# A change to a kernel

A Trainium2 kernel in Tile. Each change is traced through the code before it is run; then its result is given, and at the end why.

## The inputs

From the reference program:

~~~python
D_MODEL = 1024
BATCH = 1
SEQ = 256
DEPTH = 2
GRID_W = 64
CTX_LEN = 256
EPS = 1e-6
ROPE_THETA = 10000.0
Q_BLOCK = 128
LRU_WIDTH = 512
LRU_BLOCKS = 8
LRU_BLOCK = LRU_WIDTH // LRU_BLOCKS
CONV_W = 4
LRU_C = 8.0
MLA_HEADS = 8
MLA_Q_RANK = 256
MLA_KV_RANK = 128
MLA_NOPE = 64
MLA_ROPE = 32
MLA_V = 64
MLA_SCALE = (MLA_NOPE + MLA_ROPE) ** -0.5
GQA_HEADS = 8
GQA_KV_HEADS = 2
GQA_GROUP = GQA_HEADS // GQA_KV_HEADS
GQA_DIM = 64
GQA_SCALE = GQA_DIM ** -0.5
N_BRANCH = 3
BRANCH_W = 512
N_GROUPS = 4
EXPERTS_PER_GROUP = 8
N_EXPERTS = N_GROUPS * EXPERTS_PER_GROUP
TOP_K = 2
D_EXPERT = 256
KV_SIZES = (LRU_WIDTH, MLA_KV_RANK, MLA_ROPE, GQA_KV_HEADS * GQA_DIM, GQA_KV_HEADS * GQA_DIM)
Q_SIZES = (LRU_WIDTH, MLA_Q_RANK, GQA_HEADS * GQA_DIM, N_BRANCH * D_MODEL)
KV_SIDE = LRU_WIDTH + MLA_KV_RANK + MLA_ROPE + 2 * GQA_KV_HEADS * GQA_DIM
D_IN = KV_SIDE + LRU_WIDTH + MLA_Q_RANK + GQA_HEADS * GQA_DIM + N_BRANCH * D_MODEL
~~~

The reference program's inputs, by name, type and shape:

~~~text
x: float32 [1, 256, 1024]
c: float32 [1, 1024]
ctx: float32 [1, 256, 1024]
c_ctx: float32 [1024]
w_mod: float32 [2, 1024, 6144]
b_mod: float32 [2, 6144]
g_mix: float32 [2, 1024]
g_ffn: float32 [2, 1024]
w_in: float32 [2, 1024, 5280]
conv_w: float32 [2, 4, 512]
conv_b: float32 [2, 512]
lru_wa: float32 [2, 2, 8, 64, 64]
lru_ba: float32 [2, 2, 512]
lru_wi: float32 [2, 2, 8, 64, 64]
lru_bi: float32 [2, 2, 512]
lru_lambda: float32 [2, 2, 512]
mla_gq: float32 [2, 256]
mla_wuq: float32 [2, 256, 768]
mla_gkv: float32 [2, 128]
mla_wukv: float32 [2, 128, 1024]
gqa_gq: float32 [2, 64]
gqa_gk: float32 [2, 64]
w_branch: float32 [2, 3, 512, 1024]
w_out: float32 [2, 1024, 1024]
moe_wg: float32 [2, 1024, 4]
moe_bg: float32 [2, 4]
moe_we: float32 [2, 1024, 32]
moe_be: float32 [2, 32]
moe_w1: float32 [2, 32, 1024, 256]
moe_w3: float32 [2, 32, 1024, 256]
moe_w2: float32 [2, 32, 256, 1024]
g_final: float32 [1024]
~~~

## The kernel

This version passes the check below. Parts that the changes do not touch are left out, as marked.

~~~python
import math
import numpy as np
import concourse.bass as bass
import concourse.tile as tile
from concourse import mybir
F32 = mybir.dt.float32
F32R = mybir.dt.float32r
BF16 = mybir.dt.bfloat16
I32 = mybir.dt.int32
AF = mybir.ActivationFunctionType
ALU = mybir.AluOpType
AX = mybir.AxisListType.X
PSUM = bass.MemoryType.PSUM
D, SEQ, CTX, DEPTH = 1024, 256, 256, 2
EPS = 1e-6
CAP = 64
NE = 32
W_BLOCKS = [(0, 256), (256, 256), (512, 160), (672, 256), (928, 256), (1184, 256),
            (1440, 256), (1696, 256), (1952, 256)] + [(2208 + 256 * i, 256) for i in range(12)]
W_OFF = {}
_o = 0
for _c, _n in W_BLOCKS:
    W_OFF[_c] = (_o, _n)
    _o += 8 * _n
CI, CPM, CPG, CON, COH, CTR, CRT, CIO, CSL = 0, 128, 256, 384, 416, 448, 576, 1600, 1856
NC = 1872 + 32
SGM, SGF, SCW, SCB, SBA, SBI, SLM, SGQ, SGKV, SHQ, SHK, SBM, SBR, SWR = (
    0, 8, 16, 32, 36, 44, 52, 60, 62, 63, 64, 65, 113, 114)
NS = 114 + 8 * 36
class Net:
    def __init__(self, tc, ap, dbg=None):
        self.tc, self.nc, self.ap, self.dbg = tc, tc.nc, ap, dbg or {}
        self.fallback, self.nw, self.nc2 = True, 4, 49
    def ps(self, tag, shape=(128, 512), dt=F32, name=None):
        return self.pp.tile(list(shape), dt, tag=tag, name=name or "ps_" + tag)
    def c2(self, shape=(128, 512), dt=F32, name="c2"):
        return self.mx.tile(list(shape), dt, tag="c2", name=name)
    def c8(self, shape=(128, 4, 512), dt=F32, name="c8"):
        return self.mx.tile(list(shape), dt, tag="c8", name=name)
    def tiny(self, shape, dt=F32, name="ty"):
        return self.ty.tile(list(shape), dt, name=name)
    def dump(self, name, ap):
        if name in self.dbg:
            self.nc.sync.dma_start(self.dbg[name], ap)
    def mark(self, name, ins):
        if hasattr(self, "marks"):
            self.marks.append((name, ins.ins.name))
    def dumpi(self, name, i, ap):
        if name in self.dbg:
            self.nc.sync.dma_start(self.dbg[name][:, i, :], ap)
    def wblock(self, src, shape):
        t = self.wp.tile([128, 2048], F32, tag="w", name="wblk")
        n = int(np.prod(shape))
        v = t[:, :n]
        if len(shape) == 2:
            v = v.rearrange("p (a b) -> p a b", b=shape[1])
        self.nc.sync.dma_start(v, src)
        return v
    def win(self, l, c):
        off, n = W_OFF[c]
        return self.wblock(self.ap["w_in"][l, :, off:off + 8 * n].rearrange("p (k c) -> p k c", c=n), (8, n))
    def rsqrt(self, out, ms, shape):
        v = self.nc.vector
        y, t = out, self.tiny(shape, name="nt")
        v.tensor_scalar(y.bitcast(I32), ms.bitcast(I32), -0.5, 1597463007.0, op0=ALU.mult, op1=ALU.add)
        for _ in range(3):
            v.tensor_tensor(t, y, y, op=ALU.mult)
            v.scalar_tensor_tensor(t, t, -0.5, ms, op0=ALU.mult, op1=ALU.mult)
            v.scalar_tensor_tensor(y, t, 1.5, y, op0=ALU.add, op1=ALU.mult)
    def bcast_rows(self, ps, cols):
        for t, c in enumerate(cols):
            self.nc.tensor.transpose(ps[:, 128 * t:128 * t + 128], c, self.ident)
    def stat(self, p, j, off, T):
        sq = self.sqp.tile([128, 512], F32, tag="sq", name="sq")
        self.nc.scalar.activation(sq[:, :T], self.xT[:, j, off:off + T], AF.Square)
        q = j % 4
        self.nc.tensor.matmul(p[32 * q:32 * q + 32, :T], self.ones32, sq[:, :T], start=j < 4, stop=j >= 4)
    def rstd(self, p, T):
        nc, TT = self.nc, T // 128
        rows = self.sqp.tile([128, 512], F32, tag="rows", name="rows")
        nc.vector.tensor_copy(rows[:, :T], p[:, :T])
        pc = self.ps("t", (128, 4, 128))
        for t in range(TT):
            nc.tensor.transpose(pc[:, t, :], rows[:, 128 * t:128 * t + 128], self.ident)
        ss = self.tiny([128, TT], name="ss")
        nc.vector.reduce_sum(ss, pc[:, :TT, :].rearrange("p t (c r) -> p t c r", r=32)[:, :, :, 0], axis=AX)
        ms = self.tiny([128, TT], name="ms")
        nc.vector.tensor_scalar(ms, ss, 1.0 / D, EPS, op0=ALU.mult, op1=ALU.add)
        r = self.tiny([128, TT], name="rs")
        self.rsqrt(r, ms, [128, TT])
        return r
    def rstd_b(self, r, T):
        pb = self.ps("m")
        self.bcast_rows(pb, [r[:, t:t + 1].to_broadcast([128, 128]) for t in range(T // 128)])
        return pb
    def x_rstd(self, off, T):
        p = self.ps("m")
        for j in range(8):
            self.stat(p, j, off, T)
        return self.rstd_b(self.rstd(p, T), T)
    def norm_h(self, pb, off, T, G, SH, j, out):
        nc = self.nc
        xh = self.sqp.tile([128, 512], F32, tag="sq", name="xh")
        nc.vector.tensor_tensor(xh[:, :T], self.xT[:, j, off:off + T], pb[:, :T], op=ALU.mult)
        for s in range(T // 256):
            r = 1 - s if T == 512 else 0
            c = slice(256 * s, 256 * s + 256)
            nc.scalar.activation(out[:, c], xh[:, c], AF.Identity, bias=SH[:, j, r:r + 1], scale=G[:, j, r:r + 1])
    def split(self, src, hi, lo, eng=None):
        self.nc.scalar.activation(hi, src, AF.Copy)
        (eng or self.nc.vector).tensor_tensor(lo, src, hi.bitcast(F32), op=ALU.subtract)
    def wsplit(self, w, c0, nk, m=128, eng=None):
        t = self.mx.tile([128, 2, 8, 128], F32R, tag="sp", name="spl")
        hi, lo = t[:, 0, :nk, :m], t[:, 1, :nk, :m]
        self.split(w[:, :nk, c0:c0 + m], hi, lo, eng)
        return hi, lo
    def dense(self, p, w, x, cs, first=True, last=True, mark=None):
        hi, lo = w
        nk = len(x)
        for k in range(nk):
            xh, xl = x[k]
            i = self.nc.tensor.matmul(p, hi[:, k, :], xh[:, cs], start=first and k == 0, stop=False)
            if k == 0 and mark:
                self.mark(mark, i)
            self.nc.tensor.matmul(p, hi[:, k, :], xl[:, cs], start=False, stop=False)
            self.nc.tensor.matmul(p, lo[:, k, :], xh[:, cs], start=False, stop=last and k == nk - 1)
    def c2r(self, name="c2r"):
        return self.mx.tile([128, 512], F32R, tag="c2", name=name)
    def mod_steps(self, l, b):
        st = {}
        def step(k):
            if k == 0:
                st["p"] = self.ps("m")
            p = st["p"]
            w = self.wblock(self.ap["w_mod"][l, 128 * k:128 * k + 128, 2048 * b:2048 * b + 2048], (2048,))
            for c in range(4):
                self.nc.tensor.matmul(p[32 * c:32 * c + 32, :], self.csil[:, k, :], w[:, 512 * c:512 * c + 512],
                                      start=k == 0, stop=k == 7)
            if k == 7:
                self.mod_end(l, b, p)
        return [lambda k=k: step(k) for k in range(8)]
    def mod_end(self, l, b, p):
        nc = self.nc
        m = self.sqp.tile([128, 512], F32, tag="rows", name="mrow")
# ... lines 145 to 176 left out
    def gain(self, sc, g):
        for r in range(2):
            self.nc.vector.scalar_tensor_tensor(sc[:, :, r], sc[:, :, r], 1.0, g, op0=ALU.add, op1=ALU.mult)
    def proj(self, tag, w, c0, m, cs, hT, mark=None):
        p = self.ps(tag)
        self.dense(p[:m, cs], self.wsplit(w, c0, 8, m), hT, cs, mark=mark)
        return p
    def mixer(self, l, stat):
# ... lines 185 to 188 left out
        lo, Tq = (0, 512) if full else (256, 256)
        L, A = slice(lo, 512), slice(0, 512)
# ... lines 191 to 194 left out
        for j in range(8):
            f = self.c2(name="hf")
            self.norm_h(pb, 0, 512, M[:, 8:16, :], M[:, 0:8, :], j, f)
            hi, lw = self.c2r("hTh"), self.c2r("hTl")
            self.split(f, hi, lw, g if j % 2 else v)
            hT.append((hi, lw))
        bd = self.wblock(ap["lru_bd"][l].rearrange("p (a b) -> p a b", b=128), (16, 128))
        xc = []
        for i in range(4):
# ... lines 204 to 207 left out
            x = self.c2(name="xc")
# ... lines 209 to 216 left out
        wuq = self.mx.tile([128, 2, 768], F32, tag="wuq", name="wuq")
        nc.sync.dma_start(wuq, ap["mla_wuq"][l].rearrange("(k p) c -> p k c", p=128))
        wukv = self.mx.tile([128, 1024], F32, tag="wukv", name="wukv")
        nc.sync.dma_start(wukv, ap["mla_wukv"][l])
        sp = self.lru_sp[l]
        yr = []
        def lru(i2):
            T_, A_, G_ = {}, {}, {}
            for i in (2 * i2, 2 * i2 + 1):
                for d in range(2):
                    col = 4 * d + i
                    pr = self.ps("acc")
                    nc.tensor.matmul(pr, bd[:, (0 * 2 + d) * 4 + i, :], xc[i], start=True, stop=True)
                    pi = self.ps("acc")
                    nc.tensor.matmul(pi, bd[:, (1 * 2 + d) * 4 + i, :], xc[i], start=True, stop=True)
                    t, a, gg = self.c2(name="lt"), self.c2(name="la"), self.c2(name="lg")
                    c1 = slice(col, col + 1)
                    s.activation(t, pr, AF.Tanh, bias=self.hba[l][:, c1], scale=0.5)
                    s.activation(a, t, AF.Exp, bias=self.lru_sn[l][:, c1], scale=self.lru_sn[l][:, c1])
                    s.activation(t, t, AF.Tanh, bias=sp[:, c1], scale=sp[:, c1])
                    s.activation(gg, pi, AF.Tanh, bias=self.hbi[l][:, c1], scale=0.5)
                    v.scalar_tensor_tensor(gg, gg, 1.0, xc[i], op0=ALU.add, op1=ALU.mult)
                    T_[i, d], A_[i, d], G_[i, d] = t, a, gg
            for k, t in T_.items():
                s.activation(t, t, AF.Sqrt, scale=0.25)
            for i in (2 * i2, 2 * i2 + 1):
                for d in range(2):
                    t, a, gg = T_[i, d], A_[i, d], G_[i, d]
                    v.scalar_tensor_tensor(t, a, 1.0, t, op0=ALU.add, op1=ALU.mult)
                    g.tensor_tensor(gg, gg, t, op=ALU.mult)
                    h = t
                    if d == 0:
                        v.tensor_tensor_scan(h, a, gg, 0.0, op0=ALU.mult, op1=ALU.add)
                    else:
                        v.tensor_tensor_scan(h[:, 255::-1], a[:, 255::-1], gg[:, 255::-1], 0.0,
                                             op0=ALU.mult, op1=ALU.add)
                        v.tensor_tensor_scan(h[:, :255:-1], a[:, :255:-1], gg[:, :255:-1], h[:, 0:1],
                                             op0=ALU.mult, op1=ALU.add)
                y = self.c2(name="yr")
                g.tensor_tensor(y[:, L], T_[i, 0][:, L], T_[i, 1][:, L], op=ALU.add)
                yr.append(y)
        def sq_of(x, cs):
            q = self.sqp.tile([128, 512], F32, tag="sq", name="sqn")
            s.activation(q[:, cs], x[:, cs], AF.Square)
            return q
        def tok_major(rows, parts):
            pc = self.ps("t", (128, 4, 128))
            for t in range(4):
                n = parts(t)
                if n:
                    nc.tensor.transpose(pc[:, t, :n], rows[:n, 128 * t:128 * t + 128], self.ident[:n, :n])
            return pc
        def bc(cols, tt):
            pb = self.ps("m")
            for t in range(tt, 4):
                nc.tensor.transpose(pb[:, 128 * t:128 * t + 128], cols(t), self.ident)
            return pb
        def rope_in(x, n, perm, cs, sn):
            pr = self.ps("acc")
            nc.tensor.matmul(pr[:n, :256], perm[:n, :n], x[:n, 256:], start=True, stop=True)
            a = self.c2(name="ra")
            v.tensor_tensor(a[:n, :256], pr[:n, :256], sn[:n], op=ALU.mult)
            g.tensor_tensor(x[:n, 256:], x[:n, 256:], cs[:n], op=ALU.mult)
            g.tensor_tensor(x[:n, 256:], x[:n, 256:], a[:n, :256], op=ALU.add)
        w = self.win(l, 512)
        p = self.proj("acc", w, 0, 128, A, hT, "ckv")
        ckv = self.c2(name="ckv")
        v.tensor_copy(ckv, p)
        lru(0)
        p = self.proj("acc", w, 128, 32, A, hT)
        kr = self.c2(name="kr")
        v.tensor_copy(kr[:32], p[:32])
        w = self.win(l, 1440)
        cq = [self.c2(name="cq") for _ in range(2)]
# ... lines 291 to 300 left out
        rows = self.sqp.tile([128, 512], F32, tag="rows", name="rows")
# ... lines 302 to 319 left out
        for i in range(4):
# ... lines 321 to 323 left out
            a, x = self.c2(name="ga"), self.c2(name="gx")
            s.activation(x[:, L], p[:, L], AF.Copy)
            s.activation(a[:, L], p[:, L], AF.Square)
            g.tensor_scalar(a[:, L], a[:, L], 0.044715, 1.0, op0=ALU.mult, op1=ALU.add)
# ... lines 328 to 330 left out
            v.scalar_tensor_tensor(a[:, L], a[:, L], 0.5, yr[i][:, L], op0=ALU.mult, op1=ALU.mult)
            self.dumpi(f"yr{l}", i, a)
            hi, lw = self.c2r("y0h"), self.c2r("y0l")
            self.split(a[:, L], hi[:, L], lw[:, L])
            y0.append((hi, lw))
        V = [self.c2(name="V") for _ in range(4)]
        for t in range(4):
            p = self.ps("acc")
            nc.tensor.matmul(p, ckv[:, 128 * t:128 * t + 128], wukv[:, 512:], start=True, stop=True)
            s.activation(V[t], p, AF.Copy)
        qr = []
        for i in range(2):
            p = self.ps("acc")
            for k in range(2):
                nc.tensor.matmul(p[:, L], wuq[:, k, 512 + 128 * i:640 + 128 * i], cq[k][:, L],
                                 start=k == 0, stop=k == 1)
            q = self.c2(name="qr")
            v.tensor_copy(q[:, L], p[:, L])
            qr.append(q)
        for i in range(2):
            rope_in(qr[i], 128, self.permM, self.cosM, self.sinM)
        zT = [None] * 8
        zs = [None] * 8
        st = {}
        def merge(b, j, y):
            if j % 2 == 0:
                st["m"] = self.win(l, 2208 + 1024 * b + 128 * j)
            if j % 4 == 0:
                st["b"] = self.wblock(ap["w_branch"][l, b, :, 512 * (j // 4):512 * (j // 4) + 512]
                                      .rearrange("(k p) c -> p k c", p=128), (4, 512))
            pm = self.proj("acc", st["m"], 128 * (j % 2), 128, L, hT, f"mg{b}.{j}")
            gt = self.c2(name="gt")
            s.activation(gt[:, L], pm[:, L], AF.Tanh, scale=0.5)
            pp = self.ps("acc")
            self.dense(pp[:, L], self.wsplit(st["b"], 128 * (j % 4), 4), y, L)
            if b == 0:
                zT[j] = self.c2(name="zT")
                v.scalar_tensor_tensor(zT[j][:, L], gt[:, L], 1.0, pp[:, L], op0=ALU.add, op1=ALU.mult)
                return
            v.scalar_tensor_tensor(gt[:, L], gt[:, L], 1.0, pp[:, L], op0=ALU.add, op1=ALU.mult)
            g.tensor_tensor(zT[j][:, L], zT[j][:, L], gt[:, L], op=ALU.add)
            if b == 2:
                hi, lw = self.c2r("zh"), self.c2r("zl")
                self.split(zT[j][:, L], hi[:, L], lw[:, L])
                zs[j] = (hi, lw)
        def softmax(pS, n):
            nb = self.tiny([128, 1], name="nb")
            v.reduce_max(nb, pS[:, :n], axis=AX, negate=True)
            P = self.c2(name="P")
            sm_ = self.tiny([128, 1], name="sm")
            s.activation(P[:, :n], pS[:, :n], AF.Exp, bias=nb, accum_out=sm_)
            r = self.tiny([128, 1], name="r")
            v.reciprocal(r, sm_)
            v.tensor_scalar(P[:, :n], P[:, :n], r, None, op0=ALU.mult)
            return P
        def attend_head(kT, qT, vcols, po, half):
            for st in range(t0 // 2, 2):
                nk = 256 * (st + 1)
                Ps = []
                for qt in range(2):
                    pS = self.ps("s")
                    a = 256 * st + 128 * qt
                    nc.tensor.matmul(pS[:, :nk], qT[:, a:a + 128], kT[:, :nk], start=True, stop=True)
                    Ps.append(softmax(pS, nk))
                for c2 in range(nk // 256):
                    pt = self.ps("t", (128, 2, 256))
                    for cc in range(2):
                        for qt in range(2):
                            c = 2 * c2 + cc
                            nc.tensor.transpose(pt[:, cc, 128 * qt:128 * qt + 128], Ps[qt][:, 128 * c:128 * c + 128],
                                                self.ident)
                    PT = self.c2((128, 2, 256), name="PT")
                    s.activation(PT, pt, AF.Copy)
                    for cc in range(2):
                        c = 2 * c2 + cc
                        nc.tensor.matmul(po[64 * half:64 * half + 64, 256 * st:256 * st + 256], vcols(c), PT[:, cc, :],
                                         start=c == 0, stop=c == nk // 128 - 1)
        def y_split(po, nm, i):
            hi, lw = self.c2r("yh"), self.c2r("yl")
            self.split(po[:, L], hi[:, L], lw[:, L])
            return hi, lw
        mods = self.mod_steps(0, 1) + self.mod_steps(0, 2) if full else []
        steps = [(0, j) for j in range(8)]
        def fill(y, n, nm):
            for _ in range(n):
                b, j = steps.pop(0)
                merge(b, j, y)
                for _ in range(nm):
                    if mods:
                        mods.pop(0)()
        y1 = []
        for i in range(4):
            QT = [self.c2(name="QT") for _ in range(2)]
            KT = [self.c2(name="KT") for _ in range(2)]
            p = self.ps("acc")
            for k in range(2):
                nc.tensor.matmul(p[:, L], wuq[:, k, 128 * i:128 * i + 128], cq[k][:, L], start=k == 0, stop=k == 1)
            p2 = self.ps("acc")
            nc.tensor.matmul(p2, wukv[:, 128 * i:128 * i + 128], ckv, start=True, stop=True)
            for hh in range(2):
                s.activation(QT[hh][0:64, L], p[64 * hh:64 * hh + 64, L], AF.Copy)
                h4 = (2 * i + hh) % 4
                g.tensor_copy(QT[hh][64:96, L], qr[i // 2][32 * h4:32 * h4 + 32, L])
                v.tensor_copy(KT[hh][0:64, :], p2[64 * hh:64 * hh + 64, :])
                g.tensor_copy(KT[hh][64:96, :], kr[:32, :])
            po = self.ps("o")
            for hh in range(2):
                h = 2 * i + hh
                attend_head(KT[hh][:96], QT[hh][:96], lambda c: V[c][:, 64 * h:64 * h + 64], po, hh)
            y1.append(y_split(po, "ym", i))
            fill(y0, (2, 3, 2, 1)[i], 2)
        w = self.win(l, 672)
        p = self.proj("acc", w, 0, 128, A, hT, "gk")
        gk = self.c2(name="gk")
        v.tensor_copy(gk, p)
        p = self.proj("acc", w, 128, 128, A, hT)
        gvT = self.c2(name="gvT")
        v.tensor_copy(gvT, p)
        gq = [self.c2(name="gq") for _ in range(4)]
        for i in range(4):
# ... lines 451 to 459 left out
        rows = self.sqp.tile([128, 512], F32, tag="rows", name="rows")
# ... lines 461 to 467 left out
        rows = self.sqp.tile([128, 512], F32, tag="rows", name="rows")
# ... lines 469 to 475 left out
        def head_bc(c, tt):
            ex = self.c2((128, 4, 128), name="ex")
            g.tensor_copy(ex[:, tt:].rearrange("p t (a b) -> p t a b", b=64),
                          rs[:, tt:, c:c + 2, None].to_broadcast([128, 4 - tt, 2, 64]))
            return bc(lambda t: ex[:, t], tt)
        pb = head_bc(8, 0)
        v.scalar_tensor_tensor(gk, gk, sm[:, SHK:SHK + 1], pb, op0=ALU.mult, op1=ALU.mult)
        rope_in(gk, 128, self.permG, self.cosG, self.sinG)
        gkd = [self.c2(name="gkd") for _ in range(2)]
        for kv in range(2):
# ... lines 486 to 488 left out
        for t in range(4):
            nc.tensor.transpose(pv_[:, t, :], gvT[:, 128 * t:128 * t + 128], self.ident)
        gv = self.c2((128, 4, 128), name="gv")
        s.activation(gv, pv_, AF.Copy)
        for i in range(4):
            pb = head_bc(2 * i, t0)
# ... lines 495 to 501 left out
        y2 = []
        for i in range(4):
            po = self.ps("o")
            for hh in range(2):
                kv = i // 2
                attend_head(gkd[kv][64 * hh:64 * hh + 64], gq[i][64 * hh:64 * hh + 64],
                            lambda c: gv[:, c, 64 * kv:64 * kv + 64], po, hh)
            y2.append(y_split(po, "yg", i))
            fill(y1, 2, 2)
        steps += [(2, j) for j in range(8)]
        fill(y2, 8, 2)
        for m in mods:
            m()
# ... lines 515 to 517 left out
        def tail(j):
            self.stat(pst, j, x2, T2)
            for r in range(T2 // 256):
                nc.tensor.matmul(prt[:36, 256 * r:256 * r + 256], self.wrg[l][:, 1 - r if T2 == 512 else 0, j, :],
                                 self.xT[:, j, x2 + 256 * r:x2 + 256 * r + 256], start=j + r == 0, stop=j == 7,
                                 skip_group_check=True)
# ... lines 524 to 533 left out
    def residual(self, j, p, plo, T, xlo, G):
        for s in range(T // 256):
            x = self.xT[:, j, xlo + 256 * s:xlo + 256 * s + 256]
            r = 1 if xlo + 256 * s < 256 else 0
            self.nc.vector.scalar_tensor_tensor(x, p[:, plo + 256 * s:plo + 256 * s + 256], G[:, j, r:r + 1], x,
                                                op0=ALU.mult, op1=ALU.add)
    def route(self, l, p, rs, T):
        nc = self.nc
        v, s, g = nc.vector, nc.scalar, nc.gpsimd
        TT = T // 128
        lt = self.sqp.tile([128, 512], F32, tag="rows", name="lgT")
# ... lines 545 to 554 left out
        def b(x, n):
            return x[:, :, None].to_broadcast([128, TT, n])
        def io(n):
            return self.iota[:, None, :n].to_broadcast([128, TT, n])
        def first(eq, n, nm):
            cand = self.tiny([128, TT, n], name=nm + "c")
            v.scalar_tensor_tensor(cand, eq, -64.0, io(n), op0=ALU.mult, op1=ALU.add)
            i = self.tiny([128, TT], name=nm + "i")
            v.tensor_reduce(i, cand, axis=AX, op=ALU.min)
            oh = self.tiny([128, TT, n], name=nm + "o")
            v.tensor_tensor(oh, cand, b(i, n), op=ALU.is_equal)
            return i, oh
# ... lines 567 to 596 left out
        i2, _ = first(eq2, 8, "b")
        kp = self.mo.tile([128, 4, TT], F32, tag="kp", name="kp")
# ... lines 599 to 605 left out
        ek = self.mo.tile([128, 2, TT], F32, tag="ek", name="ek")
# ... lines 607 to 614 left out
        pr = self.ps("o", (128, 16, 32))
# ... lines 616 to 620 left out
        rk = self.mo.tile([128, 2, TT], F32, tag="rk", name="rk")
# ... lines 622 to 627 left out
        mci = self.mo.tile([128, 1], I32, tag="mci", name="mci")
        v.tensor_scalar(mci, mc, -0.498, None, op0=ALU.add)
        return kp, ek, rk, mci
    def keys(self, kp, ek, rk, T):
# ... lines 632 to 640 left out
        kr = self.mo.tile([128, 4, 512], F32, tag="krow", name="krow")
# ... lines 642 to 646 left out
    def experts(self, l, T, xlo, hh, kp, krow):
        nc = self.nc
        v, s, g = nc.vector, nc.scalar, nc.gpsimd
        TT = T // 128
        GF = self.modT[l][:, 40:48, :]
        ap = self.ap
        XG, W, H, CB, OB = {}, {}, {}, {}, {}
        def load(P):
            def blk(n, e, k):
                return self.wblock(ap[n][l, e].rearrange("(p k) f -> p k f", k=k), (k, 2048 // k))
            es = (2 * P, 2 * P + 1)
            W[P] = [[blk(n, e, k) for e in es] for n, k in (("moe_w1", 8), ("moe_w3", 8), ("moe_w2", 2))]
        def gather(q):
            kq = self.tiny([128, 2, TT], name="kq")
            v.tensor_scalar(kq, kp[:, 0:2, :], float(-256 * q), None, op0=ALU.add)
            G = self.mo.tile([128, 4, 256], F32R, tag="G", name="G", bufs=2)
# ... lines 663 to 666 left out
            xg = self.mo.tile([128, 8, 256], F32, tag="xg", name="xg", bufs=2)
            for j2 in range(4):
                p = self.ps("acc", (128, 2, 256))
# ... lines 670 to 679 left out
        def combiner(P):
            sid = self.sid[:, P:P + 1]
            Cp = self.mo.tile([128, 512], F32R, tag="C", name="C", bufs=4)
# ... lines 683 to 686 left out
            for k in range(2):
                junk = self.mo.tile([128, 512], F32, tag="junk", name="junk", bufs=1)
# ... lines 689 to 693 left out
        def up(P):
# ... lines 695 to 705 left out
            th = self.mo.tile([128, 256], F32, tag="th", name="th", bufs=2)
            s.activation(th, ph[:, 0, :], AF.Tanh, scale=0.5)
            v.scalar_tensor_tensor(th, th, 1.0, ph[:, 0, :], op0=ALU.add, op1=ALU.mult)
            he = self.mo.tile([128, 256], F32, tag="he", name="he", bufs=2)
            v.scalar_tensor_tensor(he, th, CB[P][1], ph[:, 1, :], op0=ALU.mult, op1=ALU.mult)
            H[P] = he
        def down(P):
# ... lines 713 to 717 left out
            hT = self.mo.tile([128, 2, 128], F32, tag="heT", name="heT", bufs=2)
            v.tensor_copy(hT, pt)
            ob = [self.mo.tile([128, 1024], F32R, tag="ob", name="ob", bufs=6) for _ in range(2)]
# ... lines 721 to 729 left out
        def combine(q):
            o = [OB.pop(2 * q), OB.pop(2 * q + 1)]
            c = [CB.pop(2 * q), CB.pop(2 * q + 1)]
            for j in range(8):
                p = self.ps("acc")
                n = 0
                for i in range(2):
                    for part in range(2):
                        nc.tensor.matmul(p[:, :T], o[i][part][:, 128 * j:128 * j + 128], c[i][0][:, :T],
                                         start=n == 0, stop=n == 3)
                        n += 1
                self.residual(j, p, 0, T, xlo, GF)
        for P in range(16):
# ... lines 743 to 758 left out
    def moe(self, l, pst, prt):
        nc, tc = self.nc, self.tc
        v, s = nc.vector, nc.scalar
        T = 512 if l == 0 else 256
        xlo = 512 - T
        TT = T // 128
        M = self.modT[l]
        rs = self.rstd(pst, T)
        kp, ek, rk, mci = self.route(l, prt, rs, T)
        pb = self.rstd_b(rs, T)
        hh = [self.mo.tile([128, TT, 8, 128], F32R, tag=f"hh{i}", name=f"hh{i}") for i in range(2)]
        for j4 in range(2):
            hb = [self.mo.tile([128, 2, 512], F32, tag="ob", name="hT2", bufs=6) for _ in range(2)]
            hT = [hb[j // 2][:, j % 2, :T] for j in range(4)]
            for j in range(4):
                self.norm_h(pb, xlo, T, M[:, 32:40, :], M[:, 24:32, :], 4 * j4 + j, hT[j])
            for t in range(TT):
                p = self.ps("acc", (128, 4, 16, 8))
                for jj in range(4):
                    nc.tensor.transpose(p[:, jj], hT[jj][:, 128 * t:128 * t + 128], self.ident)
                dst = [h[:, t, :, 64 * j4:64 * j4 + 64] for h in hh]
                self.split(p.rearrange("p j a k -> p k (j a)"), dst[0], dst[1])
        krow = self.keys(kp, ek, rk, T)
        self.experts(l, T, xlo, hh, kp, krow)
        if self.fallback:
            n = nc.values_load(mci[0:1, 0:1], min_val=0, max_val=8)
            with tc.If(n > 1):
                with tc.For_i(1, n, 1):
                    v.tensor_scalar(rk, rk, float(-CAP), None, op0=ALU.add)
                    krow2 = self.keys(kp, ek, rk, T)
                    self.experts(l, T, xlo, hh, kp, krow2)
    def build(self):
# ... lines 791 to 794 left out
        with es:
            cp = es.enter_context(tc.tile_pool(name="cp", bufs=1))
            self.ty = es.enter_context(tc.tile_pool(name="ty", bufs=2))
            self.sqp = es.enter_context(tc.tile_pool(name="sqp", bufs=2))
            self.wp = es.enter_context(tc.tile_pool(name="wp", bufs=self.nw))
            self.pp = es.enter_context(tc.tile_pool(name="pp", bufs=1, space=PSUM))
            _t = self.pp.tile
            nb = {"acc": 3, "s": 2, "t": 1, "o": 1, "m": 1}
            self.pp = type("PP", (), {"tile": staticmethod(lambda sh, dt, tag, name: _t(sh, dt, tag=tag, name=name, bufs=nb[tag]))})
            cst = cp.tile([128, NC], F32, name="cst")
            nc.scalar.dma_start(cst, ap["consts"])
            self.small = []
            for l in range(DEPTH):
                t = cp.tile([128, NS], F32, name=f"small{l}")
                nc.scalar.dma_start(t, ap["small"][l])
                self.small.append(t)
            cin = cp.tile([128, 24], F32, name="cin")
# ... lines 812 to 820 left out
            self.tri = cp.tile([128, 128], BF16, name="tri")
            v.tensor_copy(self.tri, cst[:, CTR:CTR + 128])
            self.onesb = cp.tile([128, 128], BF16, name="onesb")
            v.memset(self.onesb, 1.0)
            self.gfin = cin[:, 16:24]
            th = cp.tile([128, 16], F32, name="cth")
            s.activation(th, cin[:, 0:16], AF.Tanh, scale=0.5)
            v.scalar_tensor_tensor(th, th, 1.0, cin[:, 0:16], op0=ALU.add, op1=ALU.mult)
            self.csil = cp.tile([128, 8, 32], F32, name="csil")
# ... lines 830 to 832 left out
            self.modT = [cp.tile([128, 48, 2], F32, name=f"modT{l}") for l in range(DEPTH)]
            self.wrg = [cp.tile([128, 2 - l, 8, 36], F32, name=f"wrg{l}") for l in range(DEPTH)]
            self.rrow = [cp.tile([128, 2, 36], F32, name=f"rrow{l}") for l in range(DEPTH)]
# ... lines 836 to 838 left out
            self.xT = cp.tile([128, 8, 512], F32, name="xT")
            with tc.tile_pool(name="xin", bufs=1) as xp:
                xs = xp.tile([128, 4, 1024], F32, name="xs")
# ... lines 842 to 844 left out
                    p = self.ps("acc", (128, 4, 128))
# ... lines 846 to 850 left out
            for l in range(DEPTH):
                with tc.tile_pool(name="mx", bufs=1) as mx:
                    mt = mx.tile
                    nbm = {"c2": self.nc2, "sp": 2, "wuq": 1, "wukv": 1}
# ... lines 855 to 861 left out
                with tc.tile_pool(name="mo", bufs=1) as mo:
                    self.mo = mo
                    self.moe(l, pst, prt)
                self.dump(f"xe{l}", self.xT)
            with tc.tile_pool(name="fin", bufs=1) as fp:
                pb = self.x_rstd(256, 256)
                ot = fp.tile([128, 2, 1024], F32, name="ot")
                for j in range(8):
                    xn = fp.tile([128, 256], F32, tag="xn", name="xn", bufs=2)
                    v.scalar_tensor_tensor(xn, self.xT[:, j, 256:], self.gfin[:, j:j + 1], pb[:, :256],
                                           op0=ALU.mult, op1=ALU.mult)
                    p = self.ps("acc", (128, 2, 128))
# ... lines 874 to 878 left out
    def prep_cols(self, cp, l):
# ... lines 880 to 883 left out
        a = cp.tile([128, 8], F32, name=f"la{l}")
        v.tensor_scalar(a, lam, -1.0, None, op0=ALU.mult)
        v.tensor_tensor(a, a, lam, op=ALU.min)
        e = cp.tile([128, 8], F32, name=f"le{l}")
        s.activation(e, a, AF.Exp)
        d = cp.tile([128, 8], F32, name=f"ld{l}")
# ... lines 890 to 893 left out
        acc = cp.tile([128, 8], F32, name=f"lc{l}")
# ... lines 895 to 899 left out
        v.tensor_tensor(acc, acc, e, op=ALU.mult)
        m = cp.tile([128, 8], F32, name=f"lm{l}")
        v.tensor_scalar(m, lam, -1.0, 0.0, op0=ALU.mult, op1=ALU.max)
        v.scalar_tensor_tensor(acc, acc, 2.0, m, op0=ALU.mult, op1=ALU.add)
        sp = cp.tile([128, 8], F32, name=f"lsp{l}")
        v.tensor_scalar(sp, acc, 2.0, None, op0=ALU.mult)
        self.lru_sp.append(sp)
        sn = cp.tile([128, 8], F32, name=f"lsn{l}")
        v.tensor_scalar(sn, acc, -4.0, None, op0=ALU.mult)
        self.lru_sn.append(sn)
        hb = cp.tile([128, 16], F32, name=f"hb{l}")
# ... lines 911 to 913 left out
        gq = cp.tile([128, 3], F32, name=f"gqs{l}")
# ... lines 915 to 917 left out
def _rope(n, rot):
    f32 = np.float32
    rows = n // 64
    row = np.repeat(np.arange(rows), 64).astype(f32)
    col = np.tile(np.arange(64), rows).astype(f32)
    q = rot // 4
    fr = (f32(10000.0) ** (-np.arange(q, dtype=f32) / f32(q))).astype(f32)
    ang = np.concatenate([row[:, None] * fr, col[:, None] * fr], -1)
    return np.cos(ang).astype(f32), np.sin(ang).astype(f32)
# ... lines 927 to 941 left out
        cs, sn = _rope(SEQ, rot)
# ... lines 943 to 948 left out
def _cols(a):
    a = np.asarray(a)
    return a.reshape(-1, 128).T
def prepare(I):
    I = {k: np.asarray(a) for k, a in I.items()}
# ... lines 954 to 982 left out
        for gi, nm in enumerate(("lru_wa", "lru_wi")):
# ... lines 984 to 1001 left out
def kernel(**inputs):
    import concourse.bacc as _bacc
    from concourse.bass_utils import run_bass_kernel_spmd as _run
    ins = prepare(inputs)
    nc = _bacc.Bacc("TRN2", target_bir_lowering=False, num_devices=1)
    ap = {k: nc.dram_tensor(k, a.shape, mybir.dt.from_np(a.dtype), kind="ExternalInput").ap() for k, a in ins.items()}
    ap["out"] = nc.dram_tensor("out_0_dram", (1, SEQ, D), F32, kind="ExternalOutput").ap()
    with tile.TileContext(nc) as tc:
        net = Net(tc, ap)
        net.build()
    r = _run(nc, [ins], core_ids=[0])
    return r.results[0]["out_0_dram"]
~~~

## The check

Each version is built for the chip and then run in the instruction-level simulator with its race detector on. The run must end, and the outputs must be finite and agree with the reference within bounds. A version can fail by a data race, a semaphore race, a deadlock, NaN or inf, wrong values, a read of memory that it has not written, or a refusal by the build. The simulator fills memory that was never written with NaN and refuses most reads of bytes that still belong to an earlier tile. Tile gives a tile its slot at its first write; tiles of one tag take their slots in the order in which the code first writes them, while other ready work may be reordered; a deadlock over slots is found when the kernel is built. The race detector takes semaphore waits and drains, with what follows from them, as order. Queue order serves between TensorE's matmuls and transposes, except in the row-tile case below; on another engine it does not order a compute instruction's write after an earlier compute instruction's read, whatever the distance. It also counts as data races, when nothing orders them, two engines on one PSUM bank and 32-partition quadrant, reads included; two matmuls from different row tiles of one tiling mode into one bank and quadrant; and two Pool instructions in which different Q7 cores both read or both write the same 16 partitions, the cores being counted from each operand's start partition. A wait on an engine's compute instruction covers its earlier compute instructions. Most reads of SBUF or PSUM bytes last written under another tensor's name are refused, padding included.

## Change 1, to the kernel above

~~~diff
--- before.py
+++ after.py
@@ -30,13 +30,10 @@
 class Net:
     def __init__(self, tc, ap, dbg=None):
         self.tc, self.nc, self.ap, self.dbg = tc, tc.nc, ap, dbg or {}
-        self.fallback, self.nw, self.nc2 = True, 4, 49
+        self.fallback, self.nw, self.na = True, 3, 21
+        self.wcnt = self.nx = 0
     def ps(self, tag, shape=(128, 512), dt=F32, name=None):
         return self.pp.tile(list(shape), dt, tag=tag, name=name or "ps_" + tag)
-    def c2(self, shape=(128, 512), dt=F32, name="c2"):
-        return self.mx.tile(list(shape), dt, tag="c2", name=name)
-    def c8(self, shape=(128, 4, 512), dt=F32, name="c8"):
-        return self.mx.tile(list(shape), dt, tag="c8", name=name)
     def tiny(self, shape, dt=F32, name="ty"):
         return self.ty.tile(list(shape), dt, name=name)
     def dump(self, name, ap):
@@ -49,7 +46,12 @@
         if name in self.dbg:
             self.nc.sync.dma_start(self.dbg[name][:, i, :], ap)
     def wblock(self, src, shape):
-        t = self.wp.tile([128, 2048], F32, tag="w", name="wblk")
+        n = self.wcnt % (self.nw + self.nx)
+        self.wcnt += 1
+        if n < self.nw:
+            t = self.wp.tile([128, 2048], F32, tag="w", name="wblk")
+        else:
+            t = self.mo.tile([128, 2048], F32, tag="wx", name="wblk", bufs=self.nx)
         n = int(np.prod(shape))
         v = t[:, :n]
         if len(shape) == 2:
@@ -110,27 +112,29 @@
         self.nc.scalar.activation(hi, src, AF.Copy)
         (eng or self.nc.vector).tensor_tensor(lo, src, hi.bitcast(F32), op=ALU.subtract)
     def wsplit(self, w, c0, nk, m=128, eng=None):
-        t = self.mx.tile([128, 2, 8, 128], F32R, tag="sp", name="spl")
-        hi, lo = t[:, 0, :nk, :m], t[:, 1, :nk, :m]
-        self.split(w[:, :nk, c0:c0 + m], hi, lo, eng)
-        return hi, lo
+        parts = []
+        for k0 in range(0, nk, 4):
+            t = self.mx.tile([128, 2, 4, 128], F32R, tag="sp", name="spl")
+            hi, lo = t[:, 0, :, :m], t[:, 1, :, :m]
+            self.split(w[:, k0:k0 + 4, c0:c0 + m], hi, lo, eng)
+            parts += [(hi[:, k], lo[:, k]) for k in range(4)]
+        return parts
     def dense(self, p, w, x, cs, first=True, last=True, mark=None):
-        hi, lo = w
         nk = len(x)
         for k in range(nk):
-            xh, xl = x[k]
-            i = self.nc.tensor.matmul(p, hi[:, k, :], xh[:, cs], start=first and k == 0, stop=False)
+            (hi, lo), (xh, xl) = w[k], x[k]
+            i = self.nc.tensor.matmul(p, hi, xh[:, cs], start=first and k == 0, stop=False)
             if k == 0 and mark:
                 self.mark(mark, i)
-            self.nc.tensor.matmul(p, hi[:, k, :], xl[:, cs], start=False, stop=False)
-            self.nc.tensor.matmul(p, lo[:, k, :], xh[:, cs], start=False, stop=last and k == nk - 1)
-    def c2r(self, name="c2r"):
-        return self.mx.tile([128, 512], F32R, tag="c2", name=name)
+            self.nc.tensor.matmul(p, hi, xl[:, cs], start=False, stop=False)
+            self.nc.tensor.matmul(p, lo, xh[:, cs], start=False, stop=last and k == nk - 1)
+    def gr(self, tag, name, dt=F32, shape=(128, 512)):
+        return self.mx.tile(list(shape), dt, tag=tag, name=name)
     def mod_steps(self, l, b):
         st = {}
         def step(k):
             if k == 0:
-                st["p"] = self.ps("m")
+                st["p"] = self.ps("d")
             p = st["p"]
             w = self.wblock(self.ap["w_mod"][l, 128 * k:128 * k + 128, 2048 * b:2048 * b + 2048], (2048,))
             for c in range(4):
@@ -193,9 +197,9 @@
         pb = self.rstd_b(self.rstd(stat, 512), 512)
         hT = []
         for j in range(8):
-            f = self.c2(name="hf")
+            f = self.sqp.tile([128, 512], F32, tag="sq", name="hf")
             self.norm_h(pb, 0, 512, M[:, 8:16, :], M[:, 0:8, :], j, f)
-            hi, lw = self.c2r("hTh"), self.c2r("hTl")
+            hi, lw = self.gr("h", "hTh", F32R), self.gr("h", "hTl", F32R)
             self.split(f, hi, lw, g if j % 2 else v)
             hT.append((hi, lw))
         bd = self.wblock(ap["lru_bd"][l].rearrange("p (a b) -> p a b", b=128), (16, 128))
@@ -205,7 +209,7 @@
                 w = self.win(l, 128 * i)
             p = self.proj("acc", w, 128 * (i % 2), 128, A, hT, f"xr{i}")
             pv = p.rearrange("p (a b) -> p a b", b=256)
-            x = self.c2(name="xc")
+            x = self.gr("a", "xc")
             xv = x.rearrange("p (a b) -> p a b", b=256)
             cw = [sm[:, SCW + 4 * i + j:SCW + 4 * i + j + 1] for j in range(4)]
             s.activation(xv, pv, AF.Identity, bias=sm[:, SCB + i:SCB + i + 1], scale=cw[2])
@@ -225,11 +229,11 @@
             for i in (2 * i2, 2 * i2 + 1):
                 for d in range(2):
                     col = 4 * d + i
-                    pr = self.ps("acc")
+                    pr = self.ps("s")
                     nc.tensor.matmul(pr, bd[:, (0 * 2 + d) * 4 + i, :], xc[i], start=True, stop=True)
-                    pi = self.ps("acc")
+                    pi = self.ps("s")
                     nc.tensor.matmul(pi, bd[:, (1 * 2 + d) * 4 + i, :], xc[i], start=True, stop=True)
-                    t, a, gg = self.c2(name="lt"), self.c2(name="la"), self.c2(name="lg")
+                    t, a, gg = self.gr("a", "lt"), self.gr("a", "la"), self.gr("a", "lg")
                     c1 = slice(col, col + 1)
                     s.activation(t, pr, AF.Tanh, bias=self.hba[l][:, c1], scale=0.5)
                     s.activation(a, t, AF.Exp, bias=self.lru_sn[l][:, c1], scale=self.lru_sn[l][:, c1])
@@ -252,7 +256,7 @@
                                              op0=ALU.mult, op1=ALU.add)
                         v.tensor_tensor_scan(h[:, :255:-1], a[:, :255:-1], gg[:, :255:-1], h[:, 0:1],
                                              op0=ALU.mult, op1=ALU.add)
-                y = self.c2(name="yr")
+                y = self.gr("a", "yr")
                 g.tensor_tensor(y[:, L], T_[i, 0][:, L], T_[i, 1][:, L], op=ALU.add)
                 yr.append(y)
         def sq_of(x, cs):
@@ -272,22 +276,22 @@
                 nc.tensor.transpose(pb[:, 128 * t:128 * t + 128], cols(t), self.ident)
             return pb
         def rope_in(x, n, perm, cs, sn):
-            pr = self.ps("acc")
+            pr = self.ps("m")
             nc.tensor.matmul(pr[:n, :256], perm[:n, :n], x[:n, 256:], start=True, stop=True)
-            a = self.c2(name="ra")
+            a = self.gr("a", "ra")
             v.tensor_tensor(a[:n, :256], pr[:n, :256], sn[:n], op=ALU.mult)
             g.tensor_tensor(x[:n, 256:], x[:n, 256:], cs[:n], op=ALU.mult)
             g.tensor_tensor(x[:n, 256:], x[:n, 256:], a[:n, :256], op=ALU.add)
         w = self.win(l, 512)
         p = self.proj("acc", w, 0, 128, A, hT, "ckv")
-        ckv = self.c2(name="ckv")
+        ckv = self.gr("a", "ckv")
         v.tensor_copy(ckv, p)
         lru(0)
         p = self.proj("acc", w, 128, 32, A, hT)
-        kr = self.c2(name="kr")
+        kr = self.gr("a", "kr")
         v.tensor_copy(kr[:32], p[:32])
         w = self.win(l, 1440)
-        cq = [self.c2(name="cq") for _ in range(2)]
+        cq = [self.gr("a", "cq") for _ in range(2)]
         for i in range(2):
             p = self.proj("acc", w, 128 * i, 128, L, hT)
             v.tensor_copy(cq[i][:, L], p[:, L])
@@ -321,7 +325,7 @@
             if i % 2 == 0:
                 w = self.win(l, 928 + 128 * i)
             p = self.proj("acc", w, 128 * (i % 2), 128, L, hT)
-            a, x = self.c2(name="ga"), self.c2(name="gx")
+            a, x = self.gr("gt", "ga"), self.gr("gt", "gx")
             s.activation(x[:, L], p[:, L], AF.Copy)
             s.activation(a[:, L], p[:, L], AF.Square)
             g.tensor_scalar(a[:, L], a[:, L], 0.044715, 1.0, op0=ALU.mult, op1=ALU.add)
@@ -330,25 +334,9 @@
             v.scalar_tensor_tensor(a[:, L], a[:, L], 1.0, x[:, L], op0=ALU.add, op1=ALU.mult)
             v.scalar_tensor_tensor(a[:, L], a[:, L], 0.5, yr[i][:, L], op0=ALU.mult, op1=ALU.mult)
             self.dumpi(f"yr{l}", i, a)
-            hi, lw = self.c2r("y0h"), self.c2r("y0l")
+            hi, lw = self.gr("y", "yh", F32R), self.gr("y", "yl", F32R)
             self.split(a[:, L], hi[:, L], lw[:, L])
             y0.append((hi, lw))
-        V = [self.c2(name="V") for _ in range(4)]
-        for t in range(4):
-            p = self.ps("acc")
-            nc.tensor.matmul(p, ckv[:, 128 * t:128 * t + 128], wukv[:, 512:], start=True, stop=True)
-            s.activation(V[t], p, AF.Copy)
-        qr = []
-        for i in range(2):
-            p = self.ps("acc")
-            for k in range(2):
-                nc.tensor.matmul(p[:, L], wuq[:, k, 512 + 128 * i:640 + 128 * i], cq[k][:, L],
-                                 start=k == 0, stop=k == 1)
-            q = self.c2(name="qr")
-            v.tensor_copy(q[:, L], p[:, L])
-            qr.append(q)
-        for i in range(2):
-            rope_in(qr[i], 128, self.permM, self.cosM, self.sinM)
         zT = [None] * 8
         zs = [None] * 8
         st = {}
@@ -359,24 +347,24 @@
                 st["b"] = self.wblock(ap["w_branch"][l, b, :, 512 * (j // 4):512 * (j // 4) + 512]
                                       .rearrange("(k p) c -> p k c", p=128), (4, 512))
             pm = self.proj("acc", st["m"], 128 * (j % 2), 128, L, hT, f"mg{b}.{j}")
-            gt = self.c2(name="gt")
+            gt = self.gr("gt", "gt")
             s.activation(gt[:, L], pm[:, L], AF.Tanh, scale=0.5)
             pp = self.ps("acc")
             self.dense(pp[:, L], self.wsplit(st["b"], 128 * (j % 4), 4), y, L)
             if b == 0:
-                zT[j] = self.c2(name="zT")
+                zT[j] = self.gr("z", "zT")
                 v.scalar_tensor_tensor(zT[j][:, L], gt[:, L], 1.0, pp[:, L], op0=ALU.add, op1=ALU.mult)
                 return
             v.scalar_tensor_tensor(gt[:, L], gt[:, L], 1.0, pp[:, L], op0=ALU.add, op1=ALU.mult)
             g.tensor_tensor(zT[j][:, L], zT[j][:, L], gt[:, L], op=ALU.add)
             if b == 2:
-                hi, lw = self.c2r("zh"), self.c2r("zl")
+                hi, lw = self.gr("a", "zh", F32R), self.gr("a", "zl", F32R)
                 self.split(zT[j][:, L], hi[:, L], lw[:, L])
                 zs[j] = (hi, lw)
         def softmax(pS, n):
             nb = self.tiny([128, 1], name="nb")
             v.reduce_max(nb, pS[:, :n], axis=AX, negate=True)
-            P = self.c2(name="P")
+            P = self.gr("a", "P")
             sm_ = self.tiny([128, 1], name="sm")
             s.activation(P[:, :n], pS[:, :n], AF.Exp, bias=nb, accum_out=sm_)
             r = self.tiny([128, 1], name="r")
@@ -399,16 +387,24 @@
                             c = 2 * c2 + cc
                             nc.tensor.transpose(pt[:, cc, 128 * qt:128 * qt + 128], Ps[qt][:, 128 * c:128 * c + 128],
                                                 self.ident)
-                    PT = self.c2((128, 2, 256), name="PT")
+                    PT = self.gr("a", "PT", F32, (128, 2, 256))
                     s.activation(PT, pt, AF.Copy)
                     for cc in range(2):
                         c = 2 * c2 + cc
                         nc.tensor.matmul(po[64 * half:64 * half + 64, 256 * st:256 * st + 256], vcols(c), PT[:, cc, :],
                                          start=c == 0, stop=c == nk // 128 - 1)
-        def y_split(po, nm, i):
-            hi, lw = self.c2r("yh"), self.c2r("yl")
-            self.split(po[:, L], hi[:, L], lw[:, L])
-            return hi, lw
+        def y_out(po, nm, i):
+            y = self.gr("a", "y")
+            v.tensor_copy(y[:, L], po[:, L])
+            self.dumpi(f"{nm}{l}", i, y)
+            return y
+        def y_split(ys):
+            out = []
+            for y in ys:
+                hi, lw = self.gr("y", "yh", F32R), self.gr("y", "yl", F32R)
+                self.split(y[:, L], hi[:, L], lw[:, L])
+                out.append((hi, lw))
+            return out
         mods = self.mod_steps(0, 1) + self.mod_steps(0, 2) if full else []
         steps = [(0, j) for j in range(8)]
         def fill(y, n, nm):
@@ -420,33 +416,48 @@
                         mods.pop(0)()
         y1 = []
         for i in range(4):
-            QT = [self.c2(name="QT") for _ in range(2)]
-            KT = [self.c2(name="KT") for _ in range(2)]
-            p = self.ps("acc")
+            if i % 2 == 0:
+                p = self.ps("m")
+                for k in range(2):
+                    nc.tensor.matmul(p[:, L], wuq[:, k, 512 + 64 * i:640 + 64 * i], cq[k][:, L],
+                                     start=k == 0, stop=k == 1)
+                qr = self.gr("a", "qr")
+                v.tensor_copy(qr[:, L], p[:, L])
+                rope_in(qr, 128, self.permM, self.cosM, self.sinM)
+            V = self.gr("a", "V", F32, (128, 4, 128))
+            p = self.ps("m", (128, 4, 128))
+            for t in range(4):
+                nc.tensor.matmul(p[:, t, :], ckv[:, 128 * t:128 * t + 128], wukv[:, 512 + 128 * i:640 + 128 * i],
+                                 start=True, stop=True)
+            s.activation(V, p, AF.Copy)
+            QT = [self.gr("a", "QT") for _ in range(2)]
+            KT = [self.gr("a", "KT") for _ in range(2)]
+            p = self.ps("m")
             for k in range(2):
                 nc.tensor.matmul(p[:, L], wuq[:, k, 128 * i:128 * i + 128], cq[k][:, L], start=k == 0, stop=k == 1)
-            p2 = self.ps("acc")
+            p2 = self.ps("m")
             nc.tensor.matmul(p2, wukv[:, 128 * i:128 * i + 128], ckv, start=True, stop=True)
             for hh in range(2):
                 s.activation(QT[hh][0:64, L], p[64 * hh:64 * hh + 64, L], AF.Copy)
                 h4 = (2 * i + hh) % 4
-                g.tensor_copy(QT[hh][64:96, L], qr[i // 2][32 * h4:32 * h4 + 32, L])
+                g.tensor_copy(QT[hh][64:96, L], qr[32 * h4:32 * h4 + 32, L])
                 v.tensor_copy(KT[hh][0:64, :], p2[64 * hh:64 * hh + 64, :])
                 g.tensor_copy(KT[hh][64:96, :], kr[:32, :])
             po = self.ps("o")
             for hh in range(2):
                 h = 2 * i + hh
-                attend_head(KT[hh][:96], QT[hh][:96], lambda c: V[c][:, 64 * h:64 * h + 64], po, hh)
-            y1.append(y_split(po, "ym", i))
+                attend_head(KT[hh][:96], QT[hh][:96], lambda c: V[:, c, 64 * hh:64 * hh + 64], po, hh)
+            y1.append(y_out(po, "ym", i))
             fill(y0, (2, 3, 2, 1)[i], 2)
+        y1 = y_split(y1)
         w = self.win(l, 672)
         p = self.proj("acc", w, 0, 128, A, hT, "gk")
-        gk = self.c2(name="gk")
+        gk = self.gr("a", "gk")
         v.tensor_copy(gk, p)
         p = self.proj("acc", w, 128, 128, A, hT)
-        gvT = self.c2(name="gvT")
+        gvT = self.gr("a", "gvT")
         v.tensor_copy(gvT, p)
-        gq = [self.c2(name="gq") for _ in range(4)]
+        gq = [self.gr("a", "gq") for _ in range(4)]
         for i in range(4):
             if i % 2 == 0:
                 w = self.win(l, 1696 + 128 * i)
@@ -474,21 +485,21 @@
         rs = self.tiny([128, 4, 10], name="qrs")
         self.rsqrt(rs, ms, [128, 4, 10])
         def head_bc(c, tt):
-            ex = self.c2((128, 4, 128), name="ex")
+            ex = self.gr("a", "ex", F32, (128, 4, 128))
             g.tensor_copy(ex[:, tt:].rearrange("p t (a b) -> p t a b", b=64),
                           rs[:, tt:, c:c + 2, None].to_broadcast([128, 4 - tt, 2, 64]))
             return bc(lambda t: ex[:, t], tt)
         pb = head_bc(8, 0)
         v.scalar_tensor_tensor(gk, gk, sm[:, SHK:SHK + 1], pb, op0=ALU.mult, op1=ALU.mult)
         rope_in(gk, 128, self.permG, self.cosG, self.sinG)
-        gkd = [self.c2(name="gkd") for _ in range(2)]
+        gkd = [self.gr("a", "gkd") for _ in range(2)]
         for kv in range(2):
             for hh in range(2):
                 g.tensor_copy(gkd[kv][64 * hh:64 * hh + 64, :], gk[64 * kv:64 * kv + 64, :])
         pv_ = self.ps("t", (128, 4, 128))
         for t in range(4):
             nc.tensor.transpose(pv_[:, t, :], gvT[:, 128 * t:128 * t + 128], self.ident)
-        gv = self.c2((128, 4, 128), name="gv")
+        gv = self.gr("a", "gv", F32, (128, 4, 128))
         s.activation(gv, pv_, AF.Copy)
         for i in range(4):
             pb = head_bc(2 * i, t0)
@@ -506,8 +517,9 @@
                 kv = i // 2
                 attend_head(gkd[kv][64 * hh:64 * hh + 64], gq[i][64 * hh:64 * hh + 64],
                             lambda c: gv[:, c, 64 * kv:64 * kv + 64], po, hh)
-            y2.append(y_split(po, "yg", i))
+            y2.append(y_out(po, "yg", i))
             fill(y1, 2, 2)
+        y2 = y_split(y2)
         steps += [(2, j) for j in range(8)]
         fill(y2, 8, 2)
         for m in mods:
@@ -799,7 +811,7 @@
             self.wp = es.enter_context(tc.tile_pool(name="wp", bufs=self.nw))
             self.pp = es.enter_context(tc.tile_pool(name="pp", bufs=1, space=PSUM))
             _t = self.pp.tile
-            nb = {"acc": 3, "s": 2, "t": 1, "o": 1, "m": 1}
+            nb = {"acc": 2, "s": 2, "t": 1, "o": 1, "m": 1, "d": 1}
             self.pp = type("PP", (), {"tile": staticmethod(lambda sh, dt, tag, name: _t(sh, dt, tag=tag, name=name, bufs=nb[tag]))})
             cst = cp.tile([128, NC], F32, name="cst")
             nc.scalar.dma_start(cst, ap["consts"])
@@ -851,7 +863,7 @@
             for l in range(DEPTH):
                 with tc.tile_pool(name="mx", bufs=1) as mx:
                     mt = mx.tile
-                    nbm = {"c2": self.nc2, "sp": 2, "wuq": 1, "wukv": 1}
+                    nbm = {"h": 16, "y": 8, "z": 8, "a": self.na, "gt": 2, "sp": 3, "wuq": 1, "wukv": 1}
                     self.mx = type("MX", (), {"tile": staticmethod(
                         lambda sh, dt, tag, name, bufs=None: mt(sh, dt, tag=tag, name=name, bufs=nbm[tag]))})
                     pst = self.ps("m")
@@ -861,7 +873,9 @@
                 self.dump(f"xm{l}", self.xT)
                 with tc.tile_pool(name="mo", bufs=1) as mo:
                     self.mo = mo
+                    self.wcnt, self.nx = 0, (2, 5)[l]
                     self.moe(l, pst, prt)
+                self.wcnt = self.nx = 0
                 self.dump(f"xe{l}", self.xT)
             with tc.tile_pool(name="fin", bufs=1) as fp:
                 pb = self.x_rstd(256, 256)
~~~

### Trace

1. The diff, hunk by hunk.
 - `Net`: `nw` 4→3, `na` = 21, counters `wcnt`, `nx`; `c2`, `c8` are removed.
 - `wblock`: alternates between tag `w` (3 slots) and `wx` in `mo` (`nx` slots).
 - `wsplit`/`dense`: `sp` tiles of 4 k-steps, a list of (hi, lo) pairs; `gr` replaces `c2r`.
 - `mod_steps`: PSUM tag `m`→`d`.
 - `hf`: moves to `sqp` tag `sq`; `hTh`/`hTl` to tag `h`; `xc` to `a`.
 - `lru`: PSUM `acc`→`s`; lt, la, lg, yr to `a`.
 - `rope_in`: PSUM `acc`→`m`; ra, ckv, kr, cq to `a`.
 - GELU: ga, gx to `gt` (2); y0 pairs to `y` (8); the V and qr blocks are removed.
 - `merge`: gt to `gt`, zT to `z`, zh/zl to `a`; P and PT to `a`.
 - `y_split` becomes `y_out` (tag `a`) plus a later list split.
 - MLA loop: V, QT, KT are made per i and qr at i = 0 and 2, with PSUM tag `m` for the matmuls that feed them.
 - GQA: tiles to `a`; y2 is split after the loop.
 - Pools: PSUM `nb` becomes acc 2, s 2, t, o, m, d 1 each; new `nbm`; `nx` = 2 or 5 in moe.

2. PSUM space. 2+2+1+1+1+1 = 8 banks of 2 KiB, all eight. It fits exactly.

3. SBUF in the mixer. Before: 49×2 + 2×8 + 4×8 = 146 KiB for c2, sp and w. After: (16+8+8+21+2)×2 + 3×4 + 3×8 = 146 KiB. No growth. In moe, `w`+`wx` is 40 KiB at layer 0 and 64 at layer 1, against 32; at layer 1 T is 256, so hh, krow and others shrink. Parts of moe are left out, so no total can be formed.

4. `wblock` with `nx` = 0: n = wcnt % 3 < 3 always, so `mo` is untouched in the mixer. In moe `self.mo` is set on the line before `self.nx`. The reset after moe restores 0. Closed.

5. `sp` with 3 slots: does `proj` starve? nk=8 writes two tiles (k0=0, 4) before `dense` reads; `merge` then writes one for pp. Live at most 3, and each needs only earlier matmuls to finish. `hi[:, k]` is [128, m] F32R, the operand `hi[:, k, :]` was. Closed.

6. `sq` with 2 slots: f and xh now share it. First writes: xh0 (vector), f0 (scalar), xh1, f1. xh1 needs xh0's readers, the activations writing f0; f1 needs f0's `split`. Each release comes from earlier code, so nothing waits in a cycle.

7. Tag `a`, 21 slots, up to lru. xc0..3 (4), ckv (5), lru(0)'s 12 (17), yr (at most 19). Later ckv, kr, cq×2, xc2, xc3, yr0, yr1 = 8, plus 12 = 20, plus one `ra` = 21. The la and lg tiles of the lower i end before its yr is first written. The call of the second lru is not printed, but the count holds wherever it stands. No shortage is shown.

8. `lru` on `s` with 2 slots: pr, pi take both; readers are t (pr) and gg (pi). `a` first writes run t, a, gg, all from this pair, so the next pr needs only earlier first writes. Closes.

9. `gt` with 2 slots, ga and gx: x is first written, then a; the next pair waits for the earlier pair's split and multiply. `y` with 8: y0's eight tiles are last read by `fill(y0, ...)`, 2+3+2+1 = 8 merges, before `y1 = y_split(y1)`. y1 is likewise used before y2's split. Closed.

10. MLA loop, tag `m` with 1 slot. At i=0: p (qr projection) → `v.tensor_copy(qr...)` reads it; rope's pr → `ra` reads it; p for V → `s.activation(V, p, ...)`. Each has its only reader before the next `m` tile is written, so these three hand the slot on.
 Then comes:
 `p = self.ps("m")` with two matmuls into p, and `p2 = self.ps("m")` with `nc.tensor.matmul(p2, wukv..., ckv, ...)`. Both are written before any reader appears. The readers are in the hh loop:
 hh=0: `s.activation(QT[0][0:64, L], p[0:64...])`, then `v.tensor_copy(KT[0][0:64, :], p2[0:64...])`;
 hh=1: `s.activation(QT[1]..., p[64:128...])`, then `KT[1]` from p2.
 Question: can p2 get the bank?

11. p2's first write needs p's release, which depends on every accessor of p, the last being QT[1]'s activation. By itself this need not lock: that activation depends on p, not on p2, and ready work may move ahead of the p2 matmul.
 The slot order on tag `a` must then be set beside it. QT and KT take their slots at first write. The first writes in code order are QT[0] (from p), KT[0] (from p2; the line on Pool writing KT[0][64:96] comes later, and QT[0][64:96] is a second write of QT[0]), QT[1] (from p), KT[1] (from p2). Tiles of one tag are first written in that order, so QT[1] may not be first written before KT[0].

12. The chain at i=0: QT[1] follows KT[0] on tag `a`; KT[0] reads p2; p2's matmul needs the one `m` slot; that slot is freed only after QT[1] reads p[64:128]. This is a cycle QT[1] → KT[0] → p2 → release of p → QT[1]. Free `a` slots do not open it: about 10 of 21 are in use, and the order of first writes, not a lack of slots, binds. Queue reordering does not open it either, since every link is a tile dependency or the tag order. The Trainium skill's PSUM page gives eight banks of 2 KiB per partition, all spoken for in step 2; with `m` at one buffer no second `m` bank exists.

13. Check against the earlier code: p and p2 were `acc` with 3 slots, so p2 had its own bank and KT[0] could follow QT[0] at once. The cycle is new with the tag move, and it is met in layer 0 on the first trip.

14. Remaining places. `mod_steps` on `d`: one tile open for 8 steps, nothing else printed uses `d`; mod_end is partly left out. V: `p[:, t, :]`, four matmuls with start=True in disjoint columns of one bank, nothing accumulating afterwards, so clearing the bits is harmless; columns 512+128i plus 64hh match the former head h. qr: 512+64i for i=0, 2 gives 512 and 640, as before. Late in `a`: zh/zl total 16 once y2 is split, below 21. No other fault found.

15. Weighing. The one fault is the cycle over the single `m` bank and the first-write order in tag `a`. It depends on no timing and is met while slots are assigned, ahead of any run. What could spare the version is only a scheduler that lets QT[1] overtake KT[0], against the stated order. The forecast is a deadlock found at build.

Verdict before the run: it deadlocks (chance of passing: 6 in 100).

### Result

The version deadlocked.

~~~text
DeadlockException: Deadlock detected!
Tile ps_m_1104 (needed by I-1105, InstMatmult from kernel.py::439) is waiting for a slot of tag 'm' of pool 'pp' (bufs=1); all of that tag's slots are held by ps_m_1101.
Tile wblk_2790 (needed by I-2791, InstDMACopy from kernel.py::59) is waiting for a slot of tag 'w' of pool 'wp' (bufs=3); all of that tag's slots are held by wblk_2389, wblk_2455, wblk_2788.
Tile ps_acc_2391 (needed by I-2398, InstMatmult from kernel.py::126) is waiting for a slot of tag 'acc' of pool 'pp' (bufs=2); all of that tag's slots are held by ps_acc_2319, ps_acc_2352.
Tile spl_2427 (needed by I-2428, InstActivation from kernel.py::112) is waiting for a slot of tag 'sp' of pool 'mx' (bufs=3); all of that tag's slots are held by spl_2392, spl_2395, spl_2424.
If the tiles on a line above must be live at the same time, raise bufs= for their tag or give some of them another tag.
  line 1023, in kernel: with tile.TileContext(nc) as tc:
~~~

## Trying a fix

Steps 10 to 12 found this: ps_m_1104 is p2, refused the one 'm' slot that ps_m_1101, p, holds. The wblk, ps_acc and spl lines are likely later projections queued behind tag `a`. Tag `s`, idle between heads, gives p2 its own bank; `d` stays open across mod steps.

~~~diff
--- before.py
+++ after.py
@@ -436,5 +436,5 @@
             for k in range(2):
                 nc.tensor.matmul(p[:, L], wuq[:, k, 128 * i:128 * i + 128], cq[k][:, L], start=k == 0, stop=k == 1)
-            p2 = self.ps("m")
+            p2 = self.ps("s")
             nc.tensor.matmul(p2, wukv[:, 128 * i:128 * i + 128], ckv, start=True, stop=True)
             for hh in range(2):
~~~

With p2 on `s`, KT[0] can follow QT[0], so QT[1] is written and p released. Its `s` slot waits only for earlier softmax reads, and KT[1] frees it before scores need both slots. PSUM stays at eight banks; tag `a` stays near 16 of 21 in the MLA loop. The risk left is a second fault that this one hid, in left-out lines or in the moe space total. Chance of passing: 77 in 100.

The patched version passed the check.

The pass confirms that separate tags for `p` and `p2` free the build, and that this version hides no second fault from the check; it was not run on a chip. The patch cures the fault for the check, giving up `p2`'s place on `m`. The forecast's "waits only for earlier softmax reads" is false at i=0: `pr = self.ps("s")` and `pi` in `lru` are read by Tanh activations. No other printed place needs this mending.

## Why change 1 failed

Two rules decide the case. The check's text says that tiles of one tag are first written in the order in which the code writes them. Tile also releases a tile's slot only after the tile's last use. A reader of `p` that makes the first write of a later `a` tile therefore cannot pass the `a` tile filled from `p2`. Before the change, `p` and `p2` were `acc` tiles with three slots, so both could be live and the same order was harmless.

On a chip. The build stops while the instructions are being ordered, so no program exists and nothing reaches a chip.

The trace in hindsight. The forecast was right, and steps 10 to 12 decided it. One side remark is false: step 3 says that krow shrinks at layer 1, but `kr = self.mo.tile([128, 4, 512], F32, tag="krow", name="krow")` has a fixed shape, while hh, with TT in its shape, does shrink. Step 12's "about 10 of 21" is an estimate: by then the printed lines need ckv, kr, two cq, qr, V and QT[0], which is 7, with `ra` 8, besides any earlier tile not yet released. The forecast rests on neither. Step 3's moe total, step 7's place of the second lru call and step 14's `mod_end` rest on left-out lines. The patched version changes none of those lines and passes, which settles those doubts for the check.

To carry over. When two PSUM tiles are moved onto a tag with one buffer, check that every reader of the first can run before the second is written. Include the first-write order of the tag that those readers fill, since a reader may have to follow a tile fed by the second.
